# A change to a kernel

A Trainium2 kernel in Tile. Each change is traced through the code before it is run; then its result is given, and at the end why.

## The inputs

From the reference program:

~~~python
D_MODEL = 1024
BATCH = 1
SEQ = 128
DEPTH = 1
DEC_BATCH = 1
DEC_SEQ = 1024
PAST_LEN = 128
GRID_W = 64
MIX_WIDTH = D_MODEL
LRU_WIDTH = MIX_WIDTH // 2
LRU_BLOCKS = 8
LRU_BLOCK_W = LRU_WIDTH // LRU_BLOCKS
LRU_CONV_WIDTH = 4
LRU_CONV_PAD_LEFT = 2
LRU_C = 8.0
RET_WIDTH = MIX_WIDTH - LRU_WIDTH
RET_HEADS = 4
RET_HEAD_DIM = RET_WIDTH // RET_HEADS
RET_CHUNK = 128
IN_WIDTH = 2 * LRU_WIDTH + 4 * RET_WIDTH
FFN_HIDDEN = ((8 * D_MODEL // 3 + 127) // 128) * 128
FFN_CONV_WIDTH = 3
N_MOD = 6
EPS = 1e-6
kernel_name = 'hymba_rglru_retention_convffn_dit_step'
~~~

The reference program's inputs, by name, type and shape:

~~~text
x_prompt: float32 [1, 128, 1024]
x_sample: float32 [1, 1024, 1024]
state_lru_fw: float32 [1, 1, 512]
state_lru_bw: float32 [1, 1, 512]
state_ret_fw: float32 [1, 1, 4, 128, 128]
state_ret_bw: float32 [1, 1, 4, 128, 128]
c: float32 [1, 1024]
c_ctx: float32 [1024]
norm1_w: float32 [1, 1024]
w_mod: float32 [1, 1024, 6144]
b_mod: float32 [1, 6144]
w_in: float32 [1, 1024, 3072]
lru_conv_w: float32 [1, 4, 512]
lru_conv_b: float32 [1, 512]
lru_wa_fw: float32 [1, 8, 64, 64]
lru_ba_fw: float32 [1, 512]
lru_wx_fw: float32 [1, 8, 64, 64]
lru_bx_fw: float32 [1, 512]
lru_lambda_fw: float32 [1, 512]
lru_wa_bw: float32 [1, 8, 64, 64]
lru_ba_bw: float32 [1, 512]
lru_wx_bw: float32 [1, 8, 64, 64]
lru_bx_bw: float32 [1, 512]
lru_lambda_bw: float32 [1, 512]
ret_decay_fw: float32 [1, 4]
ret_decay_bw: float32 [1, 4]
ret_gn_w: float32 [1, 512]
w_out: float32 [1, 1024, 1024]
norm2_w: float32 [1, 1024]
ffn_w_gate: float32 [1, 1024, 2816]
ffn_w_up: float32 [1, 1024, 2816]
ffn_conv_w: float32 [1, 3, 3, 2816]
ffn_conv_b: float32 [1, 2816]
ffn_w_down: float32 [1, 2816, 1024]
final_norm_w: float32 [1024]
~~~

## The kernel

This version passes the check below. Parts that the changes do not touch are left out, as marked.

~~~python
import numpy as np
import concourse.bass as bass
import concourse.tile as tile
from concourse import mybir
F32 = mybir.dt.float32
F32R = mybir.dt.float32r
BF16 = mybir.dt.bfloat16
AF = mybir.ActivationFunctionType
ALU = mybir.AluOpType
MUL, ADD, SUB = ALU.mult, ALU.add, ALU.subtract
D = 1024
T = 1152
NB = 3
BW = 384
NT = 9
KD = 8
LW = 512
FH = 2816
NF = 22
EPS = 1e-6
U = T
P_N1, P_N2, P_CW, P_CB, P_GB, P_LAM, P_H0, P_GN = 0, 8, 16, 32, 36, 52, 385, 68
P_BM, P_FW, P_FB, P_NE, P_DL, P_C, P_BG = 72, 104, 302, 324, 352, 353, 369
NP = 393
AFTER = 'x2'
SEQ = 'm0 x4 x5 w0 m1 m2 w1 m3 x6 m4 w2 m5 m6 m7 x7 w3 x8 e x0 x1 x2'
RC, XS, BO = (1, 6), 9, (1, 2, 0)
WARM, NU, DSQ, M0 = 12, 14, 9, 8
XN, HLP, C0, CD, ET = ((0, 6), (1, 3)), (1, 1, 2), 6, 2, 5
PA, PB = (), (0, 2, 4, 6)
SHL = {(0, 4): (0,), (0, 5): (1,), (0, 6): (2,), (0, 7): (3,), (1, 0): (4,), (1, 1): (5,), (1, 2): (6,), (1, 3): (7,)}
TORD = (1, 2, 3, 0, 4, 5, 6, 7, 8)
DVE_SHIFT = (0, 1, 2, 3, 4, 5, 6, 7)
ORDER = ("L0 R0 L0 R0 R0 L0 R0 R0 L0 R0 L1 R1 R1 L1 R1 R1 L1 R1 R1 L1 "
         "R2 R2 L2 R2 R2 L2 R2 R2 L2 R3 R3 R3 R3 L3 R3 R3 L3 L2 L3 L3")
FIRST = (0, 12, 16, 8)
class Rot:
    def __init__(self, views):
        self.v, self.i = views, -1
    def __call__(self):
        self.i += 1
        return self.v[self.i % len(self.v)]
def body(tc, I, O):
    nc = tc.nc
    V, S, G, PE, Q = nc.vector, nc.scalar, nc.gpsimd, nc.tensor, nc.sync
    from contextlib import ExitStack
    ctx = ExitStack()
    with ctx:
        cp_ = ctx.enter_context(tc.tile_pool(name="cst", bufs=1))
        wp = ctx.enter_context(tc.tile_pool(name="wp", bufs=1))
        hp = ctx.enter_context(tc.tile_pool(name="hp", bufs=16))
        pp = ctx.enter_context(tc.tile_pool(name="pp", bufs=1, space=bass.MemoryType.PSUM))
        dp = ctx.enter_context(tc.tile_pool(name="dp", bufs=1, space=bass.MemoryType.DRAM))
        ps = pp.tile([128, 8, 512], F32, name="ps")
        ysc = dp.tile([NT, KD, 128, 128], F32, name="ysc")
        x2sc = dp.tile([NT, 128, D], F32, name="x2sc")
        rvec = dp.tile([2, 4, 128], F32, name="rvec")
        tvec = dp.tile([4, 256], F32, name="tvec")
        mrow = dp.tile([2, 2, D], F32, name="mrow")
        def new(n):
            uid[0] += 1
            return cp_.tile([128, n], F32, name="c%d" % uid[0])
        uid = [0]
        ident, par = new(128), new(NP)
        silu_c, Ac1, Bc1, Ac2, Bc2 = (new(16) for _ in range(5))
        rcol, ecol = new(28), new(28)
        negsp, halfsp = new(8), new(8)
        stat, mh = new(32), new(8)
        nlru, b1c, gcol, mc = new(8), new(16), new(16), new(56)
        def wr():
            return wp.tile([128, 1024], F32, name="wr", tag="wr", bufs=4)
        def wh():
            return wp.tile([128, 1024], F32R, name="wh", tag="wh", bufs=3)
        def wl():
            return wp.tile([128, 1024], F32R, name="wl", tag="wl", bufs=3)
        def wg():
            return wp.tile([128, 1024], F32, name="wg", tag="g", bufs=2)
        def wt():
            return wp.tile([128, 1024], F32, name="wt", tag="wt", bufs=2)
        def ht_(n=U, dt=F32R, name="h"):
            return hp.tile([128, n], dt, name=name, tag="h")
        pj = tc.tile_pool(name="pj", bufs=1)
        pq = pj.__enter__()
        def u_(name, n=U, dt=F32):
            return pq.tile([128, n], dt, name=name, tag="u", bufs=NU)
        def t_(name, n, bufs):
            return pq.tile([128, n], F32, name=name, tag=name, bufs=bufs)
        def pc(o, n=1):
            return par[:, o:o + n]
        hh = [ht_(U + 2, name="hh") for _ in range(KD)]
        hl = [ht_(U + 2, name="hl") for _ in range(KD)]
        def b3(v):
            return v.rearrange("p (b n) -> p b n", b=NB)
        def psg(b0):
            return ps[:, b0:b0 + NB, 0:BW]
        gb = Rot([0, 3])
        sbk = Rot([6, 7])
        def mm(out, l, r, start, stop):
            PE.matmul(out, l, r, start=start, stop=stop, skip_group_check=True)
        after = None
        def prep(src, n=1024, new=None):
            with tc.high_priority(offset=PREP):
                raw, h, l = (a()[:, :n] for a in new or (wr, wh, wl))
                with tc.issue_after(after) if after else ExitStack():
                    Q.dma_start(raw, src)
                S.activation(h, raw, AF.Copy)
                G.tensor_tensor(l, raw, h.bitcast(F32), SUB)
            return h, l
        def cols(b, shift):
            return slice(b * BW, (b + 1) * BW) if not shift else slice(0 if b == 0 else 2 + b * BW, 2 + (b + 1) * BW)
        def gemm_T(b0, w, xh, xl, shift=False):
            h, l = (a.rearrange("p (k m) -> p k m", m=128) for a in w)
            nk = len(xh)
            for k in range(nk):
                for i, (a, x) in enumerate(((h, xh), (h, xl), (l, xh))):
                    for b in range(NB):
                        o = slice(2 if shift and b else 0, BW + 2 if shift else BW)
                        mm(ps[:, b0 + b, o], a[:, k, :], x[k][:, cols(b, shift)],
                           k == 0 and i == 0, k == nk - 1 and i == 2)
        def row_load(c, new):
            row = new()[0:1, :]
            S.dma_start(row, I["crow"][:, c * D:(c + 1) * D])
            return row
        def silu_row(row, dst):
            S.activation(row, row, AF.Silu)
            G.partition_broadcast(dst, row)
            return dst
        xt, msc, msh = {}, {}, {}
        def x_load(t):
            n = len(xt)
            xt[t] = u_("xt", D) if 3 <= n < 6 or n == 8 else wg() if n % 6 < 2 else wr()
            return Q.dma_start(xt[t], I["x"][t * 128:(t + 1) * 128])
        def mod_load(k):
            msc[k] = u_("msc", D)
            return Q.dma_start(msc[k], I["wm"][0, k])
        def shift_load(k):
            msh[k] = wr()
            return S.dma_start(msh[k], I["wms"][k])
        crow = [wt() for c in range(2)]
        zero = t_("msk", BW, 1)
        V.memset(zero, 0.0)
        for _ in range(WARM):
            mm(ps[:, 0, :BW], zero[:, 0:128], zero, True, True)
        S.dma_start(par, I["par"])
        rows = [row_load(c, lambda: u_("row", D)) for c in (1, 0)]
        silu_row(rows[0], crow[1])
        S.dma_start(ident, I["ident"])
        x_load(3 * BO[0])
        V.memset(ecol, float(np.e))
        V.memset(mh, -0.5)
        S.activation(silu_c, pc(P_C, 16), AF.Silu)
        def x_norm(t):
            ss, rs = stat[:, t:t + 1], stat[:, 16 + t:17 + t]
            if t < DSQ:
                S.activation(mj(), xt[t], AF.Square, accum_out=ss)
            else:
                V.scalar_tensor_tensor(mj(), xt[t], 1.0, xt[t], MUL, MUL, accum_out=ss)
            V.tensor_scalar(ss, ss, 1.0 / D, EPS, MUL, ADD)
            G.tensor_tensor(rs, ss, mh[:, 0:1], ALU.pow)
            if t < XS:
                V.tensor_scalar(xt[t], xt[t], rs, None, MUL)
            else:
                S.activation(xt[t], xt[t], AF.Copy, scale=rs)
        def mj():
            return pq.tile([128, D], BF16, name="mj")
        def decays():
            sm = t_("am", BW, 1)
            lamdec = pc(P_LAM, 16)
            na, y, s, s2, p = (sm[:, 16 * i:16 * i + 16] for i in range(1, 6))
            V.tensor_scalar(na, lamdec, -1.0, None, MUL)
            V.tensor_tensor(na, na, lamdec, ALU.min)
            G.tensor_tensor(y, ecol[:, 0:16], na, ALU.pow)
            V.tensor_scalar(s, y, 2.0, None, ADD)
            V.reciprocal(s, s)
            V.tensor_tensor(s, s, y, MUL)
            V.tensor_tensor(s2, s, s, MUL)
            V.tensor_scalar(p, s2, 1.0 / 15.0, None, MUL)
            for n in (13, 11, 9, 7, 5, 3):
                V.scalar_tensor_tensor(p, p, 1.0 / n, s2, ADD, MUL)
            V.scalar_tensor_tensor(p, p, 1.0, s, ADD, MUL)
            V.tensor_scalar(na, lamdec, -1.0, 0.0, MUL, ALU.max)
            V.scalar_tensor_tensor(p, p, 2.0, na, MUL, ADD)
            V.tensor_scalar(negsp, p[:, 0:8], -8.0, None, MUL)
            V.tensor_scalar(halfsp, p[:, 0:8], 4.0, None, MUL)
            return p
        p = decays()
        def cond(v, k):
            return v.rearrange("p (c k) -> p c k", c=2)[:, :, k]
        def mod_dot(dst, k, raw, rows, junk, pin=False, cs=(1, 0), pool=()):
            for c in cs:
                if c in pool:
                    G.tensor_tensor(raw, raw, rows[c], MUL)
                    S.activation(raw, raw, AF.Copy, accum_out=dst[:, 8 * c + k:8 * c + k + 1])
                    continue
                i = V.scalar_tensor_tensor(junk if c == 1 else raw, raw, 1.0, rows[c], MUL, MUL,
                                           accum_out=dst[:, 8 * c + k:8 * c + k + 1])
                if pin and c == 1:
                    tc.keep_in_program_order(i)
        V.tensor_scalar(b1c[:, 0:8], pc(P_BM, 8), 1.0, None, ADD)
        V.tensor_scalar(b1c[:, 8:16], pc(P_BM + 24, 8), 1.0, None, ADD)
        tb4 = Rot([4, 5, 6, 7])
        def scale(k, c):
            mod_dot(Ac1, k, msc[k], crow, mj(), cs=(c,), pool=(0,) if k in PA else ())
            a = Ac1[:, 8 * c + k:8 * c + k + 1]
            V.tensor_scalar(a, a, b1c[:, k:k + 1], pc(P_N1 + k), ADD, MUL)
        def shift(k):
            if k in DVE_SHIFT:
                mod_dot(Bc1, k, msh[k], crow, mj(), pool=(0,) if k in PB else ())
                sh = cond(Bc1, k)
            else:
                b = tb4()
                for j in range(KD):
                    mm(ps[0:2, b, 0:128], silu_c[:, 2 * j:2 * j + 2], msh[k][:, j * 128:(j + 1) * 128], j == 0, j == 7)
                row = t_("sf", 128, 2)
                S.activation(row[0:2, :], ps[0:2, b, 0:128], AF.Copy)
                b = tb4()
                PE.transpose(ps[:, b, 0:2], row[0:2, :], ident[0:2, 0:2])
                sh = ps[:, b, 0:2]
            bm = pc(P_BM + 8 + k)
            S.activation(hh[k][:, 0:2], sh, AF.Identity, bias=bm)
            V.scalar_tensor_tensor(hl[k][:, 0:2], sh, bm, hh[k][:, 0:2].bitcast(F32), ADD, SUB)
        def front(k, i):
            blk = BO[i]
            if i == 0:
                scale(k, 1)
            bt = tb4()
            for j in range(3):
                PE.transpose(ps[:, bt, j * 128:(j + 1) * 128], xt[3 * blk + j][:, k * 128:(k + 1) * 128], ident)
            o = 2 + blk * BW
            for c, lo, hi in ((0, 0, 128), (1, 128, BW)) if blk == 0 else ((1, 0, BW),):
                sc = Ac1[:, 8 * c + k:8 * c + k + 1]
                h = hh[k][:, o + lo:o + hi]
                a = S.activation(h, ps[:, bt, lo:hi], AF.Copy, scale=sc)
                with tc.issue_after(a.ins):
                    for j in SHL.get((i, k), ()):
                        shift_load(j)
                if (k % 2 if HLP[i] == 2 else HLP[i]):
                    if c == 0 or blk:
                        th = t_("kb", BW, 2)
                    S.activation(th[:, lo:hi], ps[:, bt, lo:hi], AF.Copy, scale=sc)
                    G.tensor_tensor(hl[k][:, o + lo:o + hi], th[:, lo:hi], h.bitcast(F32), SUB)
                else:
                    V.scalar_tensor_tensor(hl[k][:, o + lo:o + hi], ps[:, bt, lo:hi], sc, h.bitcast(F32), MUL, SUB)
            if i == 0 and k == ET:
                for dst in [d for v in early.values() for d in v]:
                    V.tensor_copy(dst[:, 0:1], Ac1[:, 8 + k:9 + k])
            if i == 0 and 0 <= k - CD < C0:
                scale(k - CD, 0)
            if i == 1:
                if k >= C0:
                    scale(k, 0)
                shift(k)
        def m_const(i, kind, c, src):
            d = mc[:, 2 * i:2 * i + 2]
            S.activation(d, src, AF.Copy, scale=128.0 ** -0.5 if kind == "k" else 1.0)
            if kind != "x":
                return [d]
            e = mc[:, 48 + 2 * c:50 + 2 * c]
            V.tensor_scalar(e, d, pc(P_CW + 8 + c), pc(P_CB + c), MUL, ADD)
            return [e, d]
        def m_func(kind, c):
            f = {"l": AF.Gelu_apprx_tanh, "g": AF.Silu}.get(kind, AF.Identity)
            sc = 128.0 ** -0.5 if kind == "k" else 1.0
            return ((f, pc(P_CW + 8 + c)), (f, 1.0)) if kind == "x" else ((f, sc),)
        PREP = 0
        wf = []
        def wf_load(p):
            wf.append(prep(I["wfirst"][p], new=None if p < 3 else [lambda dt=dt: u_("wf", D, dt) for dt in (F32, F32R, F32R)]))
        def gemm_first(k, blk):
            h, l = (v.rearrange("p (k j m) -> p k j m", k=2, j=4)[:, k % 2] for v in wf[k // 2])
            sl = cols(blk, True)
            for j in range(4):
                for i, (w, x) in enumerate(((h, hh), (h, hl), (l, hh))):
                    mm(ps[:, j, 2 if blk else 0:BW + 2], w[:, j], x[k][:, sl], k == 0 and i == 0, k == KD - 1 and i == 2)
        early = {}
        for a in SEQ.split():
            if a == "e":
                for i, kind in zip(FIRST, "xkvq"):
                    early[i] = [u_(kind + "0") for _ in range(2 if kind == "x" else 1)]
                continue
            ld = {"w": wf_load, "m": mod_load, "s": shift_load, "x": x_load}[a[0]](int(a[1]))
            after = ld.ins if a == AFTER else after
        with tc.high_priority(offset=300):
            for j in range(3):
                x_norm(3 * BO[0] + j)
        front(0, 0)
        silu_row(rows[1], crow[0])
        evac = []
        for n, blk in enumerate(BO):
            for k in range(KD):
                if k < KD - 1:
                    front(k + 1, n)
                elif n < 2:
                    front(0, n + 1)
                gemm_first(k, blk)
                if (n, k) in XN:
                    for j in range(3):
                        x_norm(3 * BO[n + 1] + j)
                if (n, k) == RC:
                    ne = pc(P_NE, 28).rearrange("p (i h) -> p i h", h=4)
                    rc = rcol.rearrange("p (i h) -> p i h", h=4)
                    V.scalar_tensor_tensor(rc[:, 0:3], ne[:, 0:3], -1.0, p[:, None, 8:12].to_broadcast([128, 3, 4]), MUL, MUL)
                    V.scalar_tensor_tensor(rc[:, 3:7], ne[:, 3:7], -1.0, p[:, None, 12:16].to_broadcast([128, 4, 4]), MUL, MUL)
                    tc.keep_in_program_order(G.tensor_tensor(rcol, ecol, rcol, ALU.pow))
            for j, (i, kind) in enumerate(zip(FIRST, "xkvq")):
                cs = m_const(i, kind, 0, ps[:, j, 0:2]) if blk == 0 else None
                for e, (dst, (f, sc)) in enumerate(zip(early[i], m_func(kind, 0))):
                    if blk:
                        ev = S.activation(dst[:, blk * BW:(blk + 1) * BW], ps[:, j, 2:BW + 2], AF.Copy, scale=sc)
                    else:
                        S.activation(dst[:, 0:128], ps[:, j, 2:130], f, bias=cs[e][:, 0:1], scale=sc)
                        S.activation(dst[:, 128:BW], ps[:, j, 130:BW + 2], f, bias=cs[e][:, 1:2], scale=sc)
                        V.tensor_scalar(dst[:, BW:], dst[:, BW:], cs[e][:, 1:2], None, ADD)
            evac.append(ev.ins)
        vec = t_("sf", 128, 2)[:, 0:16]
        V.tensor_scalar(vec[:, 0:4], rcol[:, 4:8], pc(P_DL), None, ADD)
        V.tensor_copy(vec[:, 4:8], rcol[:, 12:16])
        V.tensor_copy(vec[:, 8:12], rcol[:, 0:4])
        V.tensor_copy(vec[:, 12:16], rcol[:, 16:20])
        b = sbk()
        PE.transpose(ps[0:16, b, 0:128], vec, ident)
        vrow = t_("so", 128, 1)
        V.tensor_copy(vrow[0:16, :], ps[0:16, b, 0:128])
        for i in range(2):
            Q.dma_start(tvec[:, i * 128:(i + 1) * 128], vrow[4 * i:4 * i + 4, :])
            Q.dma_start(rvec[i], vrow[8 + 4 * i:12 + 4 * i, :])
        def mtile(i, kind, c):
            if i in early:
                return early[i]
            dst = [u_(kind) for _ in range(2 if kind == "x" else 1)]
            w = prep(I["win"][i])
            g = gb()
            gemm_T(g, w, hh, hl, True)
            cs = m_const(i, kind, c, ps[:, g, 0:2])
            for e, (d, (f, sc)) in enumerate(zip(dst, m_func(kind, c))):
                S.activation(d[:, 0:128], ps[:, g, 2:130], f, bias=cs[e][:, 0:1], scale=sc)
                S.activation(d[:, 128:BW], ps[:, g, 130:BW + 2], f, bias=cs[e][:, 1:2], scale=sc)
                S.activation(b3(d)[:, 1:], ps[:, g + 1:g + NB, 2:BW + 2], f, bias=cs[e][:, 1:2], scale=sc)
            return dst
        def mod_bg(m, k, dst, rows, junk, raw, pin=False):
            with tc.issue_after(after) if after and m < 4 else ExitStack():
                Q.dma_start(raw, I["wm"][m, k])
            mod_dot(dst, k, raw, rows, junk, pin)
        def mod_gate(g, grow):
            for c in range(2):
                v = gcol[:, 8 * c:8 * c + 8]
                V.tensor_tensor(v, v, pc(P_BG + 8 * g, 8), ADD)
            b = sbk()
            PE.transpose(ps[0:16, b, 0:128], gcol, ident)
            S.activation(grow[0:16, 0:128], ps[0:16, b, 0:128], AF.Copy)
            Q.dma_start(mrow[g].rearrange("c (k n) -> (c k) n", n=128), grow[0:16, 0:128])
        todo = [(m, k) for m in (1, 2, 3) for k in range(KD)]
        def mod_step():
            if not todo:
                return
            m, k = todo.pop(0)
            with tc.high_priority(offset=PREP):
                mod_bg(m, k, (Bc2, Ac2, gcol)[m - 1], crow, mj(), wg(), True)
            if m == 1:
                V.tensor_scalar(cond(Bc2, k), cond(Bc2, k), pc(P_BM + 16 + k), None, ADD)
            elif m == 2:
                V.tensor_scalar(cond(Ac2, k), cond(Ac2, k), b1c[:, 8 + k:9 + k], pc(P_N2 + k), ADD, MUL)
        def lru(c):
# ... lines 364 to 374 left out
            gw = [a.rearrange("p (g m) -> p g m", m=128) for a in wgt]
            def gate(i, dst):
                g = gb()
                gemm_T(g, (gw[0][:, i, :], gw[1][:, i, :]), [xh], [xl])
                S.activation(b3(dst), psg(g), AF.Sigmoid, bias=pc(P_GB + 4 * i + c))
# ... lines 380 to 415 left out
        def ret(h):
            RK, = mtile(12 + h, "k", h)
            yield
            RV, = mtile(16 + h, "v", h)
            yield
            RVN, RSB, RSF = (u_(n) for n in ("rvn", "rsb", "rsf"))
# ... lines 422 to 430 left out
            SB, SF = (v[:, 0:1024].rearrange("p (c e) -> p c e", e=128) for v in (RSB, RSF))
# ... lines 432 to 471 left out
            RQ, = mtile(8 + h, "q", h)
            yield
            RG, = mtile(20 + h, "g", h)
            yield
            for blk in range(3):
# ... lines 477 to 513 left out
                Q.dma_start(ysc[3 * blk:3 * blk + 3, 2 * h + 1].rearrange("t p i -> p t i"),
                            RG[:, sl].rearrange("p (t i) -> p t i", i=128))
            yield
        gens = {"LR"[i] + str(c): f(c) for c in range(4) for i, f in enumerate((lru, ret))}
        for i, g in enumerate(ORDER.split()):
            PREP = 500 if i >= 10 else 100
            next(gens[g])
            if i >= M0:
                mod_step()
            if 4 not in early:
                early[4] = mtile(4, "l", 0)
        assert not todo
        Q.dma_start(O["nlru"], nlru)
        mod_gate(0, t_("so", 128, 1))
        g1 = [wg(), wg()]
        pj.__exit__(None, None, None)
        fp = ctx.enter_context(tc.tile_pool(name="fp", bufs=1))
        h2 = [fp.tile([128, KD, U], F32R, name="h2%d" % i) for i in range(2)]
# ... lines 532 to 534 left out
        Y = {}
        def y_load(t, part):
            if part == 0:
                Y[t] = (wh(), wl())
            y, (h, l) = wr(), Y[t]
            sl = slice(0, 768) if part == 0 else slice(768, 1024)
            ks = slice(0, 6) if part == 0 else slice(6, 8)
            Q.dma_start(y[:, sl].rearrange("p (k i) -> p k i", i=128), ysc[t, ks].rearrange("k p i -> p k i"))
            S.activation(h[:, sl], y[:, sl], AF.Copy)
            V.tensor_tensor(l[:, sl], y[:, sl], h[:, sl].bitcast(F32), SUB)
        def wo_prep(k):
            raw = wr()
            Q.dma_start(raw, I["wout"][k])
            S.activation(woh[k], raw, AF.Copy)
            G.tensor_tensor(wol[k], raw, woh[k].bitcast(F32), SUB)
        def nat(pair, xh, xl, w_h, w_l, first, last, hs=(0, 1)):
            for h in hs:
                for i, (a, w) in enumerate(((xh, w_h), (xh, w_l), (xl, w_h))):
                    mm(ps[:, pair + h, :], a, w[:, h * 512:(h + 1) * 512], first and i == 0, last and i == 2)
        def y_mm(t, k, pair):
            h, l = Y[t]
            sl = slice(k * 128, (k + 1) * 128)
            nat(pair, h[:, sl], l[:, sl], woh[k], wol[k], k == 0, k == KD - 1)
        def post(t, pair):
# ... lines 559 to 571 left out
            ht = fp.tile([128, KD, 128], F32, name="ht", tag="ht")
# ... lines 573 to 612 left out
        A = [(ht_(name="ah"), ht_(name="al")) for _ in range(2)]
# ... lines 614 to 635 left out
        def ffn_up(n):
            cva = cvs[n % 2]
            w = prep(I["wffn"][n, 1])
            g = 3
            gemm_T(g, w, h2h, h2l)
            with tc.high_priority(offset=150):
                V.tensor_tensor(b3(cva), b3(cva), psg(g), MUL)
            ah, al = A[n % 2] if n < NF - 1 else (h2h[0], h2l[0])
            S.activation(ah, cva, AF.Copy)
            V.tensor_tensor(al, cva, ah.bitcast(F32), SUB)
            return ah, al
        pf = Rot([6, 3, 0, 6, 3, 6, 0, 6, 0])
        AA = {}
        def down_mm(t, pair, n, w, first, last, hs=(0, 1)):
            ah, al = AA[n]
            sl = slice(t * 128, (t + 1) * 128)
            nat(pair, ah[:, sl], al[:, sl], w[0], w[1], first, last, hs)
        def hv(v):
            return v.rearrange("p (h n) -> p h n", h=2)
        def ffn_down(n):
            w = prep(I["wdown"][n])
            for t in range(NT):
                pair = pf()
                down_mm(t, pair, n, w, True, True)
                if n == 0:
                    V.tensor_copy(hv(acc[t]), ps[:, pair:pair + 2, :])
                else:
                    with tc.high_priority(offset=150):
                        V.tensor_tensor(hv(acc[t]), hv(acc[t]), ps[:, pair:pair + 2, :], ADD)
# ... lines 665 to 670 left out
        for n in range(2, NF):
# ... lines 672 to 676 left out
            if n == 2:
                crow2 = [silu_row(row_load(c, wr), wt()) for c in range(2)]
            if 3 <= n < 11:
                mod_bg(4, n - 3, gcol, crow2, fp.tile([128, D], BF16, name="mj2", tag="ht"), wr())
            if n == 11:
                mod_gate(1, wt())
                g2 = [wg(), wg()]
                for c in range(2):
                    Q.dma_start(g2[c], mrow[1, c:c + 1].to_broadcast([128, D]))
        fnw = wt()
        Q.dma_start(fnw, I["fnw"].to_broadcast([128, D]))
        def last_prep(n, h, l, fold):
            raw = wr()
            Q.dma_start(raw, I["wdown"][n])
            if fold:
                V.tensor_tensor(raw, raw, g2[1], MUL)
            S.activation(h, raw, AF.Copy)
            (G if fold else V).tensor_tensor(l, raw, h.bitcast(F32), SUB)
            return h, l
        def x2_add(t):
            x2 = wr()
            Q.dma_start(x2, x2sc[t])
            G.tensor_tensor(acc[t], acc[t], g2[0 if t == 0 else 1], MUL)
            G.tensor_tensor(acc[t], acc[t], x2, ADD)
# ... lines 701 to 730 left out
        tiles = TORD
# ... lines 732 to 738 left out
_OUTS = {"yp": (128, D), "ys": (1024, D), "nlru": (128, 8), "nret_fw": (4, 128, 128), "nret_bw": (4, 128, 128)}
def _pack(inputs):
    f = {k: np.asarray(v, dtype=np.asarray(v).dtype) for k, v in inputs.items()}
    col = lambda a, n: np.asarray(a).reshape(n, 128).T
    d = {}
    d["x"] = np.concatenate([f["x_prompt"][0], f["x_sample"][0]], 0)
    par = np.zeros((128, NP), np.float32)
    def put(o, a):
        par[:, o:o + a.shape[1]] = a
    put(P_N1, col(f["norm1_w"][0], 8))
    put(P_N2, col(f["norm2_w"][0], 8))
    put(P_CW, col(f["lru_conv_w"][0], 16))
    put(P_CB, col(f["lru_conv_b"][0], 4))
    for i, n in enumerate(("lru_ba_fw", "lru_bx_fw", "lru_ba_bw", "lru_bx_bw")):
        put(P_GB + 4 * i, col(f[n][0], 4))
    for i, s in enumerate(("fw", "bw")):
# ... lines 755 to 758 left out
    bm = f["b_mod"][0].reshape(6, D)
# ... lines 760 to 764 left out
    ne = np.stack([p + 1, 127 - p, 0 * p + 128, p + 1, 128 - p, p, 0 * p + 128], 1)
    put(P_NE, np.repeat(ne, 4, axis=1))
    par[127, P_DL] = 1.0
    for i, m in enumerate((2, 5)):
        put(P_BG + 8 * i, col(bm[m], 8))
    put(P_C, np.stack([col(f["c_ctx"], 8), col(f["c"][0], 8)], 2).reshape(128, 16))
    d["par"] = par
    d["ident"] = np.eye(128, dtype=np.float32)
    wm = f["w_mod"][0].reshape(D, 6, 8, 128).transpose(1, 2, 3, 0)
    d["wm"] = wm[[1, 3, 4, 2, 5]]
    d["wms"] = f["w_mod"][0].reshape(8, 128, 6, 8, 128)[:, :, 0].transpose(2, 1, 0, 3).reshape(8, 128, 1024)
    d["wms"] = np.stack([wm[0][k] if k in DVE_SHIFT else d["wms"][k] for k in range(8)])
    d["crow"] = np.concatenate([f["c_ctx"], f["c"][0]]).reshape(1, 2 * D)
    d["win"] = f["w_in"][0].reshape(8, 128, 24, 128).transpose(2, 1, 0, 3).reshape(24, 128, 1024)
    d["wfirst"] = d["win"][list(FIRST)].reshape(4, 128, 4, 2, 128).transpose(2, 1, 3, 0, 4).reshape(4, 128, 1024)
    wg = np.zeros((4, 128, 4, 128), np.float32)
    for i, n in enumerate(("lru_wa_fw", "lru_wx_fw", "lru_wa_bw", "lru_wx_bw")):
        for b in range(8):
            s = 64 * (b % 2)
# ... lines 784 to 793 left out
def kernel(**inputs):
# ... lines 795 to 798 left out
    I = {n: nc.dram_tensor("in_" + n, a.shape, mybir.dt.from_np(a.dtype), kind="ExternalInput").ap()
         for n, a in arrays.items()}
    O = {n: nc.dram_tensor("out_" + n, s, F32, kind="ExternalOutput").ap() for n, s in _OUTS.items()}
# ... lines 802 to 809 left out
~~~

## The check

Each version is built for the chip and then run in the instruction-level simulator with its race detector on. The run must end, and the outputs must be finite and agree with the reference within bounds. A version can fail by a data race, a semaphore race, a deadlock, NaN or inf, wrong values, a read of memory that it has not written, or a refusal by the build. The simulator fills memory that was never written with NaN and refuses most reads of bytes that still belong to an earlier tile. Tile gives a tile its slot at its first write; tiles of one tag take their slots in the order in which the code first writes them, while other ready work may be reordered; a deadlock over slots is found when the kernel is built.

## Change 1, to the kernel above

~~~diff
--- before.py
+++ after.py
@@ -22,17 +22,14 @@
 P_N1, P_N2, P_CW, P_CB, P_GB, P_LAM, P_H0, P_GN = 0, 8, 16, 32, 36, 52, 385, 68
 P_BM, P_FW, P_FB, P_NE, P_DL, P_C, P_BG = 72, 104, 302, 324, 352, 353, 369
 NP = 393
-AFTER = 'x2'
-SEQ = 'm0 x4 x5 w0 m1 m2 w1 m3 x6 m4 w2 m5 m6 m7 x7 w3 x8 e x0 x1 x2'
-RC, XS, BO = (1, 6), 9, (1, 2, 0)
-WARM, NU, DSQ, M0 = 12, 14, 9, 8
-XN, HLP, C0, CD, ET = ((0, 6), (1, 3)), (1, 1, 2), 6, 2, 5
+SEQ = 'c1 m0 p0 w0 x0 m1 x1 c0 m2 x2 w1 m3 x3 p1 m4 x4 w2 m5 x5 m6 x6 w3 m7 x7 l0 s0 l1 s1 y0 s2 y1 s3 y2 s4 y3 s5 y4 s6 y5 s7 y6 y7'
+WARM, NU, CD, DK, M0 = 8, 14, 1, 4, 8
+EXTRA = ((4, 'l', 0), (20, 'g', 0))
+CB = (6, 2)
 PA, PB = (), (0, 2, 4, 6)
-SHL = {(0, 4): (0,), (0, 5): (1,), (0, 6): (2,), (0, 7): (3,), (1, 0): (4,), (1, 1): (5,), (1, 2): (6,), (1, 3): (7,)}
 TORD = (1, 2, 3, 0, 4, 5, 6, 7, 8)
-DVE_SHIFT = (0, 1, 2, 3, 4, 5, 6, 7)
-ORDER = ("L0 R0 L0 R0 R0 L0 R0 R0 L0 R0 L1 R1 R1 L1 R1 R1 L1 R1 R1 L1 "
-         "R2 R2 L2 R2 R2 L2 R2 R2 L2 R3 R3 R3 R3 L3 R3 R3 L3 L2 L3 L3")
+ORDER = ("L0 R0 L0 R0 R0 L0 R0 R0 L0 R0 L1 R1 R1 L1 R1 R1 R1 L1 R1 L1 "
+         "L2 R2 R2 L2 R2 R2 L2 R2 R3 R2 R3 R3 R3 L3 R3 R3 L2 L3 L3 L3")
 FIRST = (0, 12, 16, 8)
 class Rot:
     def __init__(self, views):
@@ -62,7 +59,7 @@
             return cp_.tile([128, n], F32, name="c%d" % uid[0])
         uid = [0]
         ident, par = new(128), new(NP)
-        silu_c, Ac1, Bc1, Ac2, Bc2 = (new(16) for _ in range(5))
+        Ac1, Bc1, Ac2, Bc2 = (new(16) for _ in range(4))
         rcol, ecol = new(28), new(28)
         negsp, halfsp = new(8), new(8)
         stat, mh = new(32), new(8)
@@ -97,12 +94,12 @@
         sbk = Rot([6, 7])
         def mm(out, l, r, start, stop):
             PE.matmul(out, l, r, start=start, stop=stop, skip_group_check=True)
-        after = None
+        after, last_load = None, [None]
         def prep(src, n=1024, new=None):
             with tc.high_priority(offset=PREP):
                 raw, h, l = (a()[:, :n] for a in new or (wr, wh, wl))
                 with tc.issue_after(after) if after else ExitStack():
-                    Q.dma_start(raw, src)
+                    last_load[0] = Q.dma_start(raw, src)
                 S.activation(h, raw, AF.Copy)
                 G.tensor_tensor(l, raw, h.bitcast(F32), SUB)
             return h, l
@@ -117,57 +114,64 @@
                         o = slice(2 if shift and b else 0, BW + 2 if shift else BW)
                         mm(ps[:, b0 + b, o], a[:, k, :], x[k][:, cols(b, shift)],
                            k == 0 and i == 0, k == nk - 1 and i == 2)
-        def row_load(c, new):
-            row = new()[0:1, :]
-            S.dma_start(row, I["crow"][:, c * D:(c + 1) * D])
-            return row
-        def silu_row(row, dst):
-            S.activation(row, row, AF.Silu)
-            G.partition_broadcast(dst, row)
-            return dst
-        xt, msc, msh = {}, {}, {}
-        def x_load(t):
-            n = len(xt)
-            xt[t] = u_("xt", D) if 3 <= n < 6 or n == 8 else wg() if n % 6 < 2 else wr()
-            return Q.dma_start(xt[t], I["x"][t * 128:(t + 1) * 128])
+        def mj():
+            return pq.tile([128, D], BF16, name="mj")
+        def order():
+            return tc.issue_after(after) if after else ExitStack()
+        def crow_load(c):
+            row = crow[c][0:1, :]
+            with order():
+                ld = Q.dma_start(row, I["crow"][:, c * D:(c + 1) * D])
+            b = CB[c]
+            for h in range(2):
+                mm(ps[:, b + h, :], ones[0:1, :], row[:, h * 512:(h + 1) * 512], True, True)
+            S.activation(crow[c].rearrange("p (h n) -> p h n", h=2), ps[:, b:b + 2, :], AF.Silu)
+            return ld
+        xs, xb, msc, msh = {}, {}, {}, {}
+        def x_load(k):
+            xs[k] = u_("xs")[:, BW:]
+            with order():
+                return Q.dma_start(xs[k], I["xt"][k, :, BW:])
+        def y_load(k):
+            xb[k] = t_(*YT[k])
+            with order():
+                return Q.dma_start(xb[k], I["xt"][k, :, :BW])
         def mod_load(k):
-            msc[k] = u_("msc", D)
-            return Q.dma_start(msc[k], I["wm"][0, k])
+            msc[k] = wg() if k % 2 else wr()
+            with order():
+                return Q.dma_start(msc[k], I["wm"][0, k])
         def shift_load(k):
             msh[k] = wr()
-            return S.dma_start(msh[k], I["wms"][k])
+            with order():
+                return Q.dma_start(msh[k], I["wms"][k])
+        def par_load(i):
+            with order():
+                return Q.dma_start(ident, I["ident"]) if i else Q.dma_start(par, I["par"])
+        YT = [(n, BW, c) for n, c in (("kb", 2), ("qf", 1), ("qb", 1), ("am", 1), ("kb", 2), ("qf", 1), ("qb", 1), ("am", 1))]
         crow = [wt() for c in range(2)]
+        ones = t_("so", 128, 1)
+        V.memset(ones, 1.0)
         zero = t_("msk", BW, 1)
         V.memset(zero, 0.0)
         for _ in range(WARM):
             mm(ps[:, 0, :BW], zero[:, 0:128], zero, True, True)
-        S.dma_start(par, I["par"])
-        rows = [row_load(c, lambda: u_("row", D)) for c in (1, 0)]
-        silu_row(rows[0], crow[1])
-        S.dma_start(ident, I["ident"])
-        x_load(3 * BO[0])
         V.memset(ecol, float(np.e))
         V.memset(mh, -0.5)
-        S.activation(silu_c, pc(P_C, 16), AF.Silu)
-        def x_norm(t):
-            ss, rs = stat[:, t:t + 1], stat[:, 16 + t:17 + t]
-            if t < DSQ:
-                S.activation(mj(), xt[t], AF.Square, accum_out=ss)
-            else:
-                V.scalar_tensor_tensor(mj(), xt[t], 1.0, xt[t], MUL, MUL, accum_out=ss)
-            V.tensor_scalar(ss, ss, 1.0 / D, EPS, MUL, ADD)
-            G.tensor_tensor(rs, ss, mh[:, 0:1], ALU.pow)
-            if t < XS:
-                V.tensor_scalar(xt[t], xt[t], rs, None, MUL)
-            else:
-                S.activation(xt[t], xt[t], AF.Copy, scale=rs)
-        def mj():
-            return pq.tile([128, D], BF16, name="mj")
+        PREP = 0
+        wf = []
+        def wf_load(p):
+            wf.append(prep(I["wfirst"][p], new=None if p < 3 else (wr, lambda: u_("wf", D, F32R), lambda: u_("wf", D, F32R))))
+        def wl_load(i):
+            wf.append(prep(I["win"][EXTRA[i][0]], new=(wr, lambda: u_("wf", D, F32R), lambda: u_("wf", D, F32R))))
+        for a in SEQ.split():
+            ld = {"w": wf_load, "m": mod_load, "s": shift_load, "x": x_load, "y": y_load, "c": crow_load,
+                  "p": par_load, "l": wl_load}[a[0]](int(a[1])) or last_load[0]
+            after = ld.ins
         def decays():
-            sm = t_("am", BW, 1)
+            sm = t_("sf", 128, 2)
             lamdec = pc(P_LAM, 16)
             na, y, s, s2, p = (sm[:, 16 * i:16 * i + 16] for i in range(1, 6))
-            V.tensor_scalar(na, lamdec, -1.0, None, MUL)
+            tc.keep_in_program_order(V.tensor_scalar(na, lamdec, -1.0, None, MUL))
             V.tensor_tensor(na, na, lamdec, ALU.min)
             G.tensor_tensor(y, ecol[:, 0:16], na, ALU.pow)
             V.tensor_scalar(s, y, 2.0, None, ADD)
@@ -182,8 +186,11 @@
             V.scalar_tensor_tensor(p, p, 2.0, na, MUL, ADD)
             V.tensor_scalar(negsp, p[:, 0:8], -8.0, None, MUL)
             V.tensor_scalar(halfsp, p[:, 0:8], 4.0, None, MUL)
-            return p
-        p = decays()
+            ne = pc(P_NE, 28).rearrange("p (i h) -> p i h", h=4)
+            rc = rcol.rearrange("p (i h) -> p i h", h=4)
+            V.scalar_tensor_tensor(rc[:, 0:3], ne[:, 0:3], -1.0, p[:, None, 8:12].to_broadcast([128, 3, 4]), MUL, MUL)
+            V.scalar_tensor_tensor(rc[:, 3:7], ne[:, 3:7], -1.0, p[:, None, 12:16].to_broadcast([128, 4, 4]), MUL, MUL)
+            tc.keep_in_program_order(G.tensor_tensor(rcol, ecol, rcol, ALU.pow))
         def cond(v, k):
             return v.rearrange("p (c k) -> p c k", c=2)[:, :, k]
         def mod_dot(dst, k, raw, rows, junk, pin=False, cs=(1, 0), pool=()):
@@ -198,58 +205,41 @@
                     tc.keep_in_program_order(i)
         V.tensor_scalar(b1c[:, 0:8], pc(P_BM, 8), 1.0, None, ADD)
         V.tensor_scalar(b1c[:, 8:16], pc(P_BM + 24, 8), 1.0, None, ADD)
-        tb4 = Rot([4, 5, 6, 7])
+        SS = u_("ss")
         def scale(k, c):
             mod_dot(Ac1, k, msc[k], crow, mj(), cs=(c,), pool=(0,) if k in PA else ())
             a = Ac1[:, 8 * c + k:8 * c + k + 1]
             V.tensor_scalar(a, a, b1c[:, k:k + 1], pc(P_N1 + k), ADD, MUL)
         def shift(k):
-            if k in DVE_SHIFT:
-                mod_dot(Bc1, k, msh[k], crow, mj(), pool=(0,) if k in PB else ())
-                sh = cond(Bc1, k)
-            else:
-                b = tb4()
-                for j in range(KD):
-                    mm(ps[0:2, b, 0:128], silu_c[:, 2 * j:2 * j + 2], msh[k][:, j * 128:(j + 1) * 128], j == 0, j == 7)
-                row = t_("sf", 128, 2)
-                S.activation(row[0:2, :], ps[0:2, b, 0:128], AF.Copy)
-                b = tb4()
-                PE.transpose(ps[:, b, 0:2], row[0:2, :], ident[0:2, 0:2])
-                sh = ps[:, b, 0:2]
-            bm = pc(P_BM + 8 + k)
+            mod_dot(Bc1, k, msh[k], crow, mj(), pool=(0,) if k in PB else ())
+            sh, bm = cond(Bc1, k), pc(P_BM + 8 + k)
             S.activation(hh[k][:, 0:2], sh, AF.Identity, bias=bm)
             V.scalar_tensor_tensor(hl[k][:, 0:2], sh, bm, hh[k][:, 0:2].bitcast(F32), ADD, SUB)
-        def front(k, i):
-            blk = BO[i]
-            if i == 0:
-                scale(k, 1)
-            bt = tb4()
-            for j in range(3):
-                PE.transpose(ps[:, bt, j * 128:(j + 1) * 128], xt[3 * blk + j][:, k * 128:(k + 1) * 128], ident)
-            o = 2 + blk * BW
-            for c, lo, hi in ((0, 0, 128), (1, 128, BW)) if blk == 0 else ((1, 0, BW),):
-                sc = Ac1[:, 8 * c + k:8 * c + k + 1]
-                h = hh[k][:, o + lo:o + hi]
-                a = S.activation(h, ps[:, bt, lo:hi], AF.Copy, scale=sc)
-                with tc.issue_after(a.ins):
-                    for j in SHL.get((i, k), ()):
-                        shift_load(j)
-                if (k % 2 if HLP[i] == 2 else HLP[i]):
-                    if c == 0 or blk:
-                        th = t_("kb", BW, 2)
-                    S.activation(th[:, lo:hi], ps[:, bt, lo:hi], AF.Copy, scale=sc)
-                    G.tensor_tensor(hl[k][:, o + lo:o + hi], th[:, lo:hi], h.bitcast(F32), SUB)
-                else:
-                    V.scalar_tensor_tensor(hl[k][:, o + lo:o + hi], ps[:, bt, lo:hi], sc, h.bitcast(F32), MUL, SUB)
-            if i == 0 and k == ET:
-                for dst in [d for v in early.values() for d in v]:
-                    V.tensor_copy(dst[:, 0:1], Ac1[:, 8 + k:9 + k])
-            if i == 0 and 0 <= k - CD < C0:
-                scale(k - CD, 0)
-            if i == 1:
-                if k >= C0:
-                    scale(k, 0)
-                shift(k)
+        def modulate(k, c, src, lo, hi):
+            sc = Ac1[:, 8 * c + k:8 * c + k + 1]
+            h = hh[k][:, 2 + lo:2 + hi]
+            S.activation(h, src, AF.Copy, scale=sc)
+            V.scalar_tensor_tensor(hl[k][:, 2 + lo:2 + hi], src, sc, h.bitcast(F32), MUL, SUB)
+        def square(k, src, sl):
+            if k == 0:
+                S.activation(SS[:, sl], src, AF.Square)
+            else:
+                S.activation(src, src, AF.Square)
+                G.tensor_tensor(SS[:, sl], SS[:, sl], src, ADD)
+        def norm(blks, b):
+            n = len(blks)
+            t0, nt = 3 * blks[0], 3 * n
+            for i in range(nt):
+                mm(ps[:, b, i:i + 1], SS[:, (t0 + i) * 128:(t0 + i + 1) * 128], ones[:, 0:1], True, True)
+            ss, rs = stat[:, t0:t0 + nt], stat[:, 16 + t0:16 + t0 + nt]
+            V.tensor_scalar(ss, ps[:, b, 0:nt], 1.0 / D, EPS, MUL, ADD)
+            G.tensor_tensor(rs, ss, mh[:, 0:1].to_broadcast([128, nt]), ALU.pow)
+            r = SS[:, t0 * 128:(t0 + nt) * 128]
+            V.tensor_tensor(r.rearrange("p (t i) -> p t i", i=128), ident[:, None, :].to_broadcast([128, nt, 128]),
+                            rs[:, :, None].to_broadcast([128, nt, 128]), MUL)
+            for i, blk in enumerate(blks):
+                mm(ps[:, b + i, 0:BW], ones, SS[:, blk * BW:(blk + 1) * BW], True, True)
+            S.activation(r.rearrange("p (b n) -> p b n", b=n), ps[:, b:b + n, 0:BW], AF.Copy)
         def m_const(i, kind, c, src):
             d = mc[:, 2 * i:2 * i + 2]
             S.activation(d, src, AF.Copy, scale=128.0 ** -0.5 if kind == "k" else 1.0)
@@ -262,56 +252,70 @@
             f = {"l": AF.Gelu_apprx_tanh, "g": AF.Silu}.get(kind, AF.Identity)
             sc = 128.0 ** -0.5 if kind == "k" else 1.0
             return ((f, pc(P_CW + 8 + c)), (f, 1.0)) if kind == "x" else ((f, sc),)
-        PREP = 0
-        wf = []
-        def wf_load(p):
-            wf.append(prep(I["wfirst"][p], new=None if p < 3 else [lambda dt=dt: u_("wf", D, dt) for dt in (F32, F32R, F32R)]))
-        def gemm_first(k, blk):
-            h, l = (v.rearrange("p (k j m) -> p k j m", k=2, j=4)[:, k % 2] for v in wf[k // 2])
-            sl = cols(blk, True)
-            for j in range(4):
-                for i, (w, x) in enumerate(((h, hh), (h, hl), (l, hh))):
-                    mm(ps[:, j, 2 if blk else 0:BW + 2], w[:, j], x[k][:, sl], k == 0 and i == 0, k == KD - 1 and i == 2)
-        early = {}
-        for a in SEQ.split():
-            if a == "e":
-                for i, kind in zip(FIRST, "xkvq"):
-                    early[i] = [u_(kind + "0") for _ in range(2 if kind == "x" else 1)]
-                continue
-            ld = {"w": wf_load, "m": mod_load, "s": shift_load, "x": x_load}[a[0]](int(a[1]))
-            after = ld.ins if a == AFTER else after
+        def m_finish(kind, c, dst, cs):
+            for e, (d, (f, sc)) in enumerate(zip(dst, m_func(kind, c))):
+                S.activation(d[:, 0:128], dst[-1][:, 0:128], f, bias=cs[e][:, 0:1], scale=sc)
+                S.activation(d[:, 128:], dst[-1][:, 128:], f, bias=cs[e][:, 1:2], scale=sc)
+        def w_first(j, k):
+            if j >= 4:
+                return [v[:, k * 128:(k + 1) * 128] for v in wf[j]]
+            return [v.rearrange("p (k j m) -> p k j m", k=2, j=4)[:, k % 2, j] for v in wf[k // 2]]
+        def part(k, js, blks, bank, by_tile):
+            prod = [(j, i, w, x) for j in js for i, (w, x) in enumerate(zip((0, 0, 1), (hh, hl, hh)))]
+            for j, i, w, x in prod if by_tile else sorted(prod, key=lambda q: q[1]):
+                for blk in blks:
+                    mm(ps[:, bank(j, blk), 2 if blk else 0:BW + 2], w_first(j, k)[w], x[k][:, cols(blk, True)],
+                       k == 0 and i == 0, k == KD - 1 and i == 2)
+        def sample(k):
+            scale(k, 1)
+            modulate(k, 1, xs[k], BW, T)
+        def block0(k):
+            modulate(k, 0, xb[k][:, 0:128], 0, 128)
+            modulate(k, 1, xb[k][:, 128:], 128, BW)
+            shift(k)
+        early, raws = {}, []
         with tc.high_priority(offset=300):
-            for j in range(3):
-                x_norm(3 * BO[0] + j)
-        front(0, 0)
-        silu_row(rows[1], crow[0])
-        evac = []
-        for n, blk in enumerate(BO):
+            sample(0)
+        for k in range(KD):
+            if k < KD - 1:
+                sample(k + 1)
+            part(k, range(4), (1, 2), lambda j, blk: 2 * j + blk - 1, k == KD - 1)
+            square(k, xs[k], slice(BW, T))
+            if k >= CD:
+                scale(k - CD, 0)
+        for j, kind in enumerate("xkvq"):
+            early[FIRST[j]] = dst = [u_(kind + "0") for _ in range(2 if kind == "x" else 1)]
+            S.activation(dst[-1][:, BW:].rearrange("p (b n) -> p b n", b=2), ps[:, 2 * j:2 * j + 2, 2:BW + 2], AF.Copy)
+        norm((1, 2), 0)
+        for n, (i, kind, c) in enumerate(EXTRA):
             for k in range(KD):
-                if k < KD - 1:
-                    front(k + 1, n)
-                elif n < 2:
-                    front(0, n + 1)
-                gemm_first(k, blk)
-                if (n, k) in XN:
-                    for j in range(3):
-                        x_norm(3 * BO[n + 1] + j)
-                if (n, k) == RC:
-                    ne = pc(P_NE, 28).rearrange("p (i h) -> p i h", h=4)
-                    rc = rcol.rearrange("p (i h) -> p i h", h=4)
-                    V.scalar_tensor_tensor(rc[:, 0:3], ne[:, 0:3], -1.0, p[:, None, 8:12].to_broadcast([128, 3, 4]), MUL, MUL)
-                    V.scalar_tensor_tensor(rc[:, 3:7], ne[:, 3:7], -1.0, p[:, None, 12:16].to_broadcast([128, 4, 4]), MUL, MUL)
-                    tc.keep_in_program_order(G.tensor_tensor(rcol, ecol, rcol, ALU.pow))
-            for j, (i, kind) in enumerate(zip(FIRST, "xkvq")):
-                cs = m_const(i, kind, 0, ps[:, j, 0:2]) if blk == 0 else None
-                for e, (dst, (f, sc)) in enumerate(zip(early[i], m_func(kind, 0))):
-                    if blk:
-                        ev = S.activation(dst[:, blk * BW:(blk + 1) * BW], ps[:, j, 2:BW + 2], AF.Copy, scale=sc)
-                    else:
-                        S.activation(dst[:, 0:128], ps[:, j, 2:130], f, bias=cs[e][:, 0:1], scale=sc)
-                        S.activation(dst[:, 128:BW], ps[:, j, 130:BW + 2], f, bias=cs[e][:, 1:2], scale=sc)
-                        V.tensor_scalar(dst[:, BW:], dst[:, BW:], cs[e][:, 1:2], None, ADD)
-            evac.append(ev.ins)
+                part(k, (4 + n,), (1, 2), lambda j, blk: 2 * n + blk + 1, False)
+                if n == 0 and k < CD:
+                    scale(KD - CD + k, 0)
+            if n == 0:
+                for j in range(4):
+                    d = early[FIRST[j]][-1][:, BW:]
+                    V.tensor_tensor(d, d, SS[:, BW:], MUL)
+            early[i] = [u_("e")]
+            V.tensor_tensor(early[i][0][:, BW:].rearrange("p (b n) -> p b n", b=2), ps[:, 2 * n + 2:2 * n + 4, 2:BW + 2],
+                            SS[:, BW:].rearrange("p (b n) -> p b n", b=2), MUL)
+        c_bank = lambda j, blk: (6, 7, 0, 1, 2, 3)[j]
+        FK = tuple(zip(FIRST, "xkvq", (0,) * 4)) + EXTRA
+        for k in range(KD):
+            block0(k)
+            square(k, xb[k], slice(0, BW))
+            if k == DK:
+                decays()
+            if k == KD - 1:
+                norm((0,), 4)
+            part(k, range(len(FK)), (0,), c_bank, k == KD - 1)
+        for j, (i, kind, c) in enumerate(FK):
+            dst = early[i]
+            b = c_bank(j, 0)
+            cs = m_const(i, kind, c, ps[:, b, 0:2])
+            V.tensor_tensor(dst[-1][:, :BW], ps[:, b, 2:BW + 2], SS[:, :BW], MUL)
+            m_finish(kind, c, dst, cs)
+        gb()
         vec = t_("sf", 128, 2)[:, 0:16]
         V.tensor_scalar(vec[:, 0:4], rcol[:, 4:8], pc(P_DL), None, ADD)
         V.tensor_copy(vec[:, 4:8], rcol[:, 12:16])
@@ -332,10 +336,8 @@
             g = gb()
             gemm_T(g, w, hh, hl, True)
             cs = m_const(i, kind, c, ps[:, g, 0:2])
-            for e, (d, (f, sc)) in enumerate(zip(dst, m_func(kind, c))):
-                S.activation(d[:, 0:128], ps[:, g, 2:130], f, bias=cs[e][:, 0:1], scale=sc)
-                S.activation(d[:, 128:BW], ps[:, g, 130:BW + 2], f, bias=cs[e][:, 1:2], scale=sc)
-                S.activation(b3(d)[:, 1:], ps[:, g + 1:g + NB, 2:BW + 2], f, bias=cs[e][:, 1:2], scale=sc)
+            V.tensor_tensor(b3(dst[-1]), ps[:, g:g + NB, 2:BW + 2], b3(SS), MUL)
+            m_finish(kind, c, dst, cs)
             return dst
         def mod_bg(m, k, dst, rows, junk, raw, pin=False):
             with tc.issue_after(after) if after and m < 4 else ExitStack():
@@ -520,8 +522,6 @@
             next(gens[g])
             if i >= M0:
                 mod_step()
-            if 4 not in early:
-                early[4] = mtile(4, "l", 0)
         assert not todo
         Q.dma_start(O["nlru"], nlru)
         mod_gate(0, t_("so", 128, 1))
@@ -675,9 +675,11 @@
                 ffn_down(n - 1)
             AA[n] = ffn_up(n)
             if n == 2:
-                crow2 = [silu_row(row_load(c, wr), wt()) for c in range(2)]
+                crow = [wt() for c in range(2)]
+                for c in range(2):
+                    crow_load(c)
             if 3 <= n < 11:
-                mod_bg(4, n - 3, gcol, crow2, fp.tile([128, D], BF16, name="mj2", tag="ht"), wr())
+                mod_bg(4, n - 3, gcol, crow, fp.tile([128, D], BF16, name="mj2", tag="ht"), wr())
             if n == 11:
                 mod_gate(1, wt())
                 g2 = [wg(), wg()]
@@ -742,6 +744,7 @@
     col = lambda a, n: np.asarray(a).reshape(n, 128).T
     d = {}
     d["x"] = np.concatenate([f["x_prompt"][0], f["x_sample"][0]], 0)
+    d["xt"] = d["x"].T.reshape(8, 128, T)
     par = np.zeros((128, NP), np.float32)
     def put(o, a):
         par[:, o:o + a.shape[1]] = a
@@ -772,8 +775,7 @@
     d["ident"] = np.eye(128, dtype=np.float32)
     wm = f["w_mod"][0].reshape(D, 6, 8, 128).transpose(1, 2, 3, 0)
     d["wm"] = wm[[1, 3, 4, 2, 5]]
-    d["wms"] = f["w_mod"][0].reshape(8, 128, 6, 8, 128)[:, :, 0].transpose(2, 1, 0, 3).reshape(8, 128, 1024)
-    d["wms"] = np.stack([wm[0][k] if k in DVE_SHIFT else d["wms"][k] for k in range(8)])
+    d["wms"] = wm[0]
     d["crow"] = np.concatenate([f["c_ctx"], f["c"][0]]).reshape(1, 2 * D)
     d["win"] = f["w_in"][0].reshape(8, 128, 24, 128).transpose(2, 1, 0, 3).reshape(24, 128, 1024)
     d["wfirst"] = d["win"][list(FIRST)].reshape(4, 128, 4, 2, 128).transpose(2, 1, 3, 0, 4).reshape(4, 128, 1024)
~~~

### Trace

1. The hunks, in order.
- Constants: `SEQ`, `RC`, `XN`, `SHL` and others go or change. `NU` stays 14, `WARM` is 8, `CD` 1, `DK` 4; `CB = (6, 2)` and `EXTRA` are new.
- `silu_c` is dropped.
- `prep` stores its DMA in `last_load`.
- Loads: `crow_load` uses tag `wt`, tile `ones` (tag `so`, bufs 1) and banks 6-7 or 2-3. `x_load` uses tag `u`, `y_load` uses `kb`/`qf`/`qb`/`am`, and `mod_load`/`shift_load` use `wr` or `g`. `wf_load(3)` and `wl_load` use `wr` plus two `u` each.
- `decays` moves to tag `sf` and takes over the `rcol` work.
- `SS = u_("ss")` is new; `modulate`, `square` and `norm` replace `front` and `x_norm`.
- The first GEMM is rebuilt over banks 0-7, then 2-5, then 6, 7, 0-3.
- `mtile` multiplies by `SS`.
- The early `mtile(4, "l", 0)` is removed.
- The FFN part at `n == 2` calls `crow_load` again.
- `_pack` adds `xt` and simplifies `wms`.

2. `crow_load(1)`: the DMA fills row 0 of `crow[1]`. `mm(ps[:, b + h, :], ones[0:1, :], row[:, h * 512:(h + 1) * 512], True, True)` runs with K=1, M=128, N=512 into banks 2 and 3. Silu then overwrites the whole tile from PSUM. Each output fills exactly one bank, both operands are F32 in SBUF, and ScalarE may read PSUM. Is row 0 overwritten while it is being read? The Silu consumes the matmuls' output, so it follows them. The broadcast is sound.

3. Shapes in `norm((1, 2), 0)`: `t0 = 3`, `nt = 6`. The column sums use `SS[:, 384:512]` and so on as the stationary operand against `ones[:, 0:1]`, giving [128,1] columns of bank 0. `rs` is [128,6]. Diagonal blocks go back into `SS`, and `ones.T @ diag` puts each token's factor on all partitions, in banks 0 and 1. GpSimd touches only `stat` and `mh`, never PSUM. The arithmetic agrees with an RMS factor applied after the GEMM, because the shift columns 0:2 are evacuated without `SS`.

4. Banks of the first GEMM. `2 * j + blk - 1` for j=0..3 gives 0..7. EXTRA n=0 gives `2*0 + blk + 1` = 2, 3 and n=1 gives 4, 5. The third pass gives 6, 7, 0, 1, 2, 3, and `norm((0,), 4)` uses bank 4. Does a `start` clear another open group? Each group has its own bank, so no. For k = 0, both orders of `prod` issue the i=0 product first for each bank. For k = 7, `by_tile` or the sort leaves i=2 last.

5. Tag `u`, counted in first-write order. `u_` is `pq.tile(..., tag="u", bufs=NU)`, so every name shares 14 slots.
- `x0` to `x7`: `xs[k] = u_("xs")[:, BW:]`, 8 tiles, running total 8.
- `w3`: `(wr, lambda: u_("wf", D, F32R), lambda: u_("wf", D, F32R))`, 2 tiles, total 10.
- `l0`: 2 tiles, total 12.
- `l1`: 2 tiles, total 14.
- `SS`: first written by `S.activation(SS[:, sl], src, AF.Square)` in `square(0, ...)`, tile number 15.
All 14 earlier tiles are first written inside the `SEQ` loop, which stands before the `SS` write in the code. Tiles of one tag keep that order, so `SS` cannot get a slot ahead of `l1`.

6. Which of the 14 can be given back before `SS` is written?
- `xs[0]`: `sample(0)` reads it, and then the very instruction that first writes `SS` reads it as `src`. It stays live through that instruction.
- `xs[1]`: `square(1)` ends with `G.tensor_tensor(SS[:, sl], SS[:, sl], src, ADD)`, which needs `SS` written already. `xs[2]` to `xs[7]` are the same.
- `w3`'s pair: `w_first(j, k)` reads `wf[3]` for k = 6 and 7, also in the last pass with `blks = (0,)`. That pass is beyond the evacuations. Bank 0 of its j=2 product is written after `norm((1, 2), 0)` has used bank 0, and that norm reads `SS`.
- `l0`'s pair (`wf[4]`): its final use is in the block-0 pass, bank 2. This follows the EXTRA n=0 evacuation from banks 2 and 3, `V.tensor_tensor(early[i][0]..., SS[:, BW:]...)`, which reads `SS`.
- `l1`'s pair (`wf[5]`): its block-0 product goes to bank 3, which the same evacuation reads.
So each of the 14 tiles waits on `SS`, and `SS` waits on one of them.

7. Could the loads stall sooner and change the count? Tag `wr` has four slots, in the order m0, w0, m2, w1, m4, w2, m6, w3, l0, s0, and so on. The `m` tiles are freed by `scale`, and the `w` raws by their Copy and GpSimd subtract. None of these needs `SS`. `wh` and `wl` receive only w0, w1, w2, three each. If the loads did stall, `SS` would only stand further back in its tag's order. Nothing here frees a slot.

8. Is there relief from the scheduler through `with tc.high_priority(offset=300)` around `sample(0)`? It reorders `scale` and `modulate` only. Their outputs are `Ac1`, `hh` and `hl`, none of tag `u`. Priority does not add a fifteenth slot, so the cycle of step 6 stands.

9. Block-0 loads. `YT` has `kb` twice (bufs 2), then `qf`, `qb`, `am`, then the same again. y0 and y1 sit in `kb`, y2 in `qf`, y3 in `qb`. The listed tuples are kb, qf, qb, am, kb, qf, qb, am. That corrects the placement just given: y0 and y4 take the two `kb` slots, while y5, y6, y7 wait for y1, y2, y3. Those are released by `block0(k)` and `square(k, ...)` in rising k, so this tag order alone does not close a loop.

10. The late use of `ones`. Tag `so` has one slot. `vrow = t_("so", 128, 1)` is first written by `V.tensor_copy(vrow[0:16, :], ps[0:16, b, 0:128])` with b = 6 from `sbk`. At `n == 2`, `crow_load(c)` reads `ones[0:1, :]` again. No printed line gives `ones` another tile, and `pj.__exit__` has already run; the left-out body lines may hold one, and no guess is made. On the printed lines, `vrow` needs `ones` released, the last reader of `ones` for c=0 writes banks 6 and 7, and bank 6 must first be read by the `vrow` copy. That is a second cycle over a slot. How the builder treats a tile of a closed pool is not shown.

11. Remaining places. `decays` takes an `sf` tile and finishes `rcol` before `vec` takes the next of two, so that is clear. PE's reading of `ident` and `ones` in F32 is legal. `gb()` only advances the rotation so that the next GEMM takes banks 3-5. `_pack` forms `xt` as [8,128,1152], and `I["xt"][k, :, BW:]` is [128,768], which equals the 768 columns left in `xs[k]`.

12. Weighing. The `u` shortage comes first and holds on every schedule: 8 + 2 + 2 + 2 = 14 live tiles against `NU = 14`, with `SS` as the fifteenth and all fourteen needing it. The `so` cycle comes later and leans on unseen lines for its certainty. No wrong value or unwritten read was found ahead of them. The forecast is a deadlock over slots, expected to be found while the kernel is built.

Verdict before the run: it deadlocks (chance of passing: 5 in 100).

### Result

The version deadlocked.

~~~text
DeadlockException: Deadlock detected!
Tile ss_238 (needed by I-273, InstActivation from kernel.py::225) is waiting for a slot of tag 'u' of pool 'pj' (bufs=14); all of that tag's slots are held by wf_183, wf_184, wf_193, wf_194, wf_201, wf_202, xs_139, xs_143, xs_151, xs_161, xs_166, xs_176, xs_180, xs_190.
Tile qf_228 (needed by I-229, InstDMACopy from kernel.py::138) is waiting for a slot of tag 'qf' (without tag= or offset=, a tile's tag is its name) of pool 'pj' (bufs=1); all of that tag's slots are held by qf_212.
If the tiles on a line above must be live at the same time, raise bufs= for their tag or give some of them another tag.
  line 804, in kernel: with tile.TileContext(nc, schedule_with_timeline_sim=True) as tc:
~~~

## Trying a fix

Steps 5 and 6 found the `ss_238` fault: its `u` line names `wf` six times and `xs` eight, filling `bufs=14`. Reserving `SS` before `SEQ` makes `l1`'s second tile wait for `xs[0]` instead. Step 10's `so` cycle is mended too: the FFN part gets its own `ones`.

~~~diff
--- before.py
+++ after.py
@@ -150,4 +150,6 @@
         YT = [(n, BW, c) for n, c in (("kb", 2), ("qf", 1), ("qb", 1), ("am", 1), ("kb", 2), ("qf", 1), ("qb", 1), ("am", 1))]
         crow = [wt() for c in range(2)]
+        SS = u_("ss")
+        V.memset(SS[:, 0:1], 0.0)
         ones = t_("so", 128, 1)
         V.memset(ones, 1.0)
@@ -206,5 +208,4 @@
         V.tensor_scalar(b1c[:, 0:8], pc(P_BM, 8), 1.0, None, ADD)
         V.tensor_scalar(b1c[:, 8:16], pc(P_BM + 24, 8), 1.0, None, ADD)
-        SS = u_("ss")
         def scale(k, c):
             mod_dot(Ac1, k, msc[k], crow, mj(), cs=(c,), pool=(0,) if k in PA else ())
@@ -676,4 +677,6 @@
             AA[n] = ffn_up(n)
             if n == 2:
+                ones = wr()[:, 0:128]
+                V.memset(ones, 1.0)
                 crow = [wt() for c in range(2)]
                 for c in range(2):
~~~

With `SS` first, 8 `xs` releases serve `l1`'s second tile, five early tiles and two `e` tiles; 6 + 1 + 5 + 2 = 14 exactly. `vrow` can follow the first `ones`, and no pool grows. The main risk is the part after it: `SS` and the early `g` hold two `u` slots more than before while left-out `lru` and `ret` lines take theirs, so a hidden slot cycle may show. Chance of passing: 56 in 100.

The patched version passed the check.

The run confirms that the two edits together end the deadlock. Only the reserving of `SS` touches tag `u`, so that edit cures the reported shortage. The patched version was not run on a chip. The feared slot cycle in the left-out `lru` and `ret` lines did not appear. The patch cures the fault and keeps `EXTRA` and its loads. In it `l1`'s second tile waits for a released slot, and the FFN part uses one more `wr` tile. The reserving of `SS` was not tested without the `ones` hunk, so that hunk is not proven necessary.

## Why change 1 failed

The settled rule decides the case: tiles of one tag are first written in code order. A tile whose first write stands behind a full set of holders gets no slot if every holder's last use is, or depends on, that same write. Before the change there was no `SS`: `x_norm` scaled `xt` before the GEMM, so releasing an `xt` tile did not depend on such a later tile.

On a chip. The build stops while the instructions are being ordered, so no program exists and nothing reaches a chip.

The trace in hindsight. Steps 5 and 6 decided it.

Step 5 is false in the order it gives: `SEQ` has `w3` before `x7`, so the totals run 7 after `x6`, 9 after `w3` and 10 after `x7`. The count of fourteen before `SS` stands.

Step 9 is false in "y0 and y1 sit in `kb`, y2 in `qf`, y3 in `qb`": y0 is in `kb`, y1 in `qf`, y2 in `qb`, y3 in `am`. The step withdraws this only in part, though its waits (y5 on y1) are right and match the `qf` line.

Step 8 is false in "Their outputs are `Ac1`, `hh` and `hl`": `scale` also writes `mj()`, which is not tag `u` either.

Step 10's `so` cycle is neither confirmed nor refuted: the message names no `so` tile, and the patched version mends both places at once, so no run had the `u` shortage cured with the old `ones` kept.

Step 7 is false in "`SS` would only stand further back in its tag's order": that order is the code's, so a stalled load would leave `SS` fifteenth. The conclusion that no slot is freed stands.

To carry over. When a change adds a tile to a shared tag, or moves other first writes of the tag ahead of one, count the tag's first writes in code order up to that tile. If the count before it is `bufs` or more, check that some holder's last use does not itself need the new tile.
